# A change to a kernel

A Trainium2 kernel in raw Bass. Each change is traced through the code before it is run; then its result is given, and at the end why.

## The inputs

From the reference program:

~~~python
D_MODEL = 1024
BATCH = 1
SEQ = 2048
DEPTH = 2
CHUNK = 64
Q_BLOCK = 128
ROPE_THETA = 10000.0
EPS = 1e-6
DIFF_HEADS = 4
DIFF_HEAD_DIM = 64
DIFF_V_DIM = 2 * DIFF_HEAD_DIM
DIFF_QK = DIFF_HEADS * 2 * DIFF_HEAD_DIM
DIFF_WIDTH = DIFF_HEADS * DIFF_V_DIM
POOL_WINDOWS = (2, 4, 8, 16)
POOL_GROUPS = len(POOL_WINDOWS)
POOL_WIDTH = D_MODEL // 2
POOL_GROUP_DIM = POOL_WIDTH // POOL_GROUPS
AB_WIDTH = DIFF_WIDTH + POOL_WIDTH
AB_IN = 2 * DIFF_QK + DIFF_WIDTH + POOL_WIDTH + AB_WIDTH
SWA_HEADS = 16
SWA_KV_HEADS = 2
SWA_GROUP = SWA_HEADS // SWA_KV_HEADS
SWA_HEAD_DIM = 64
SWA_WIDTH = SWA_HEADS * SWA_HEAD_DIM
SWA_KV = SWA_KV_HEADS * SWA_HEAD_DIM
SWA_WINDOW = 128
WINDOW_CHUNKS = SWA_WINDOW // CHUNK
C_IN = SWA_WIDTH + 2 * SWA_KV + SWA_WIDTH
N_EVEN = (DEPTH + 1) // 2
N_ODD = DEPTH // 2
kernel_name = "hybrid_diffattn_pool_swa_sandwich"
_drawn_inputs = setup_inputs
def setup_inputs(seed: int = 0) -> dict:
    key = jax.random.key(seed)
    ks = jax.random.split(key, 12)
    f32 = jnp.float32
    nrm = lambda k, shape, s: jax.random.normal(k, shape, f32) * s
    return {
        "x": nrm(ks[0], (BATCH, SEQ, D_MODEL), 1.0),
        "norm_pre": 1.0 + nrm(ks[1], (DEPTH, D_MODEL), 0.05),
        "norm_post": 1.0 + nrm(ks[2], (DEPTH, D_MODEL), 0.05),
        "ab_w_in": nrm(ks[3], (N_EVEN, D_MODEL, AB_IN), D_MODEL ** -0.5),
        "ab_w_out": nrm(ks[4], (N_EVEN, AB_WIDTH, D_MODEL), AB_WIDTH ** -0.5),
        "diff_lambda": nrm(ks[5], (N_EVEN, 4, DIFF_HEAD_DIM), 0.1),
        "diff_subln": 1.0 + nrm(ks[6], (N_EVEN, DIFF_V_DIM), 0.05),
        "pool_w": nrm(ks[7], (N_EVEN, POOL_GROUPS, POOL_GROUP_DIM, POOL_GROUP_DIM), POOL_GROUP_DIM ** -0.5),
        "pool_scale": 1.0 + nrm(ks[8], (N_EVEN, POOL_WIDTH), 0.1),
        "c_w_in": nrm(ks[9], (N_ODD, D_MODEL, C_IN), D_MODEL ** -0.5),
        "c_w_out": nrm(ks[10], (N_ODD, SWA_WIDTH, D_MODEL), SWA_WIDTH ** -0.5),
        "c_sinks": nrm(ks[11], (N_ODD, SWA_HEADS), 0.5),
    }
def setup_inputs(seed=0):
    import zlib
    import numpy as np
    out = dict(_drawn_inputs(seed))
    spreads = {}
    factors = {'c_sinks': 8.0}
    for name, (base, spread) in spreads.items():
        noise = np.random.default_rng([zlib.crc32(name.encode()), seed]).standard_normal(out[name].shape)
        drawn = base * np.exp(spread * noise) if base else spread * noise
        out[name] = __import__('jax').numpy.asarray(drawn.astype(out[name].dtype))
    for name, factor in factors.items():
        out[name] = (out[name] * factor).astype(out[name].dtype)
    return out
~~~

## The kernel

This version passes the check below. Parts that the changes do not touch are left out, as marked.

~~~python
from contextlib import ExitStack
import numpy as np
import concourse.bass as bass
from concourse import mybir
F32 = mybir.dt.float32
F32R = mybir.dt.float32r
ALU = mybir.AluOpType
ACT = mybir.ActivationFunctionType
AX = mybir.AxisListType
P = 128
SEQ = 2048
DM = 1024
KT = DM // P
TT = SEQ // P
# ... lines 15 to 19 left out
HD = 64
# ... lines 21 to 55 left out
def phase_constants(nc, c, a):
    with ExitStack() as ctx:
# ... lines 58 to 91 left out
        def _(dve):
# ... lines 93 to 95 left out
            dve.tensor_tensor(lam_prod[:], lam_in[:, 0:4:2], lam_in[:, 1:4:2], ALU.mult).then_inc(step, 1)
            dve.wait_ge(step, 1)
            dve.reduce_sum(lam_sum[:], lam_prod[:], AX.X).then_inc(step, 1)
            dve.tensor_scalar(c.subln[:], subln_in[:], 1.0 - LAMBDA_INIT, None, ALU.mult)
# ... lines 100 to 108 left out
def norm_and_transpose(nc, c, src, gain, hn_hi, hn_lo):
    with ExitStack() as ctx:
        def sb(name, shape, dt=F32):
            return ctx.enter_context(nc.sbuf_tensor(name, shape, dt))
        def sem(name):
            return c.semaphore(nc, ctx, (name))
# ... lines 115 to 125 left out
        scaled = [sem(f"x_scaled{b}") for b in range(2)]
# ... lines 127 to 130 left out
        tiles = src.rearrange("(t p) d -> t p d", p=P)
# ... lines 132 to 136 left out
        def _(sp):
            sp.dma_start(g[:], bcast_row(gain, DM)).then_inc(g_loaded, 16)
            for b in range(2):
                sp.dma_start(x[b][:], tiles[b]).then_inc(x_loaded[b], 16)
            with sp.Fori(0, TT // 2 - 1) as i:
                for b in range(2):
                    sp.wait_ge(scaled[b], i + 1)
                    sp.dma_start(x[b][:], tiles[2 * i + 2 + b]).then_inc(x_loaded[b], 16)
        @block.scalar
        def _(act):
# ... lines 147 to 165 left out
            last = TT // 2 - 1
            stats(1, last, 4 * last + 2)
            evacuate(0, last, 2 * last)
            evacuate(1, last, 2 * last + 1)
        @block.vector
        def _(dve):
            def scale(b, i):
                dve.wait_ge(rstd_ready[b], i + 1)
                dve.wait_ge(turned[b], i + 1)
                dve.scalar_tensor_tensor(xs[b][:], x[b][:], rstd[b][:], g[:], ALU.mult, ALU.mult
                                         ).then_inc(scaled[b], 1)
# ... lines 177 to 184 left out
            dve.scalar_tensor_tensor(xs[0][:], x[0][:], rstd[0][:], g[:], ALU.mult, ALU.mult).then_inc(scaled[0], 1)
            dve.wait_ge(rstd_ready[1], 1)
            dve.scalar_tensor_tensor(xs[1][:], x[1][:], rstd[1][:], g[:], ALU.mult, ALU.mult).then_inc(scaled[1], 1)
            with dve.Fori(0, TT // 2 - 1) as i:
                for b in range(2):
                    evacuate(b, i, 2 * i + b)
                    dve.wait_ge(rstd_ready[b], i + 2)
                    dve.scalar_tensor_tensor(xs[b][:], x[b][:], rstd[b][:], g[:], ALU.mult, ALU.mult
                                             ).then_inc(scaled[b], 1)
            last = TT // 2 - 1
            for b in range(2):
                evacuate(b, last, 2 * last + b)
        @block.tensor
        def _(pe):
            def turn(b, i):
                pe.wait_ge(scaled[b], i + 1)
# ... lines 201 to 210 left out
def in_projection(nc, name, c, w, hn_hi, hn_lo, parts, out, load=None):
    groups = sum(2 * n for n, _, _ in parts)
    w_groups = w.rearrange("(k p) n -> p k n", p=P)
    with ExitStack() as ctx:
        def sb(nm, shape, dt=F32):
            return ctx.enter_context(nc.sbuf_tensor(f"{name}_{nm}", shape, dt))
        def sem(nm):
            return c.semaphore(nc, ctx, (f"{name}_{nm}"))
# ... lines 219 to 235 left out
        def walk(eng, step, first=0):
            done, ropes = 0, 0
            for at, (pairs, even, odd) in enumerate(parts):
                looped = pairs - 1 if at == len(parts) - 1 else pairs
                turned = [kind in ("query", "rope") for kind in (even, odd)]
                per = sum(turned)
                def pair(i, last):
                    for b, kind in enumerate((even, odd)):
                        m = done // 2 + i
                        r = ropes + per * i + (b if turned[0] else 0)
                        step(2 * m + b, m, b, r, kind, last)
# ... lines 247 to 256 left out
        def _(sp):
# ... lines 258 to 272 left out
            def step(n, m, b, r, kind, last):
                if not last:
# ... lines 275 to 286 left out
        def _(act):
# ... lines 288 to 296 left out
            def step(n, m, b, r, kind, last):
# ... lines 298 to 300 left out
                        act.wait_ge(stored[s], 16 * (n + 1))
                        act.activation(stage[s][:], c.bank[4 * b + s][:],
                                       ACT.Silu if kind == "silu" else ACT.Copy).then_inc(bank_free[b], 1)
                if not last:
                    act.wait_ge(product[b], 4 * m + 4)
                    split(m + 1, b)
            walk(act, step)
        @block.gpsimd
        def _(pool):
            pool.sem_inc(roped, 2)
            def split(m, b):
                pool.wait_ge(hi_ready[b], m + 1)
                pool.tensor_tensor(w_lo[b][:], w_raw[b][:], w_hi[b][:].bitcast(F32), ALU.subtract
                                   ).then_inc(lo_ready[b], 1)
            split(0, 0)
            split(0, 1)
            def step(n, m, b, r, kind, last):
                if kind in ("query", "rope"):
                    for s in range(NSB):
                        pool.wait_ge(bank_free[b], 4 * m + s + 5)
                        pool.wait_ge(stored[s], 16 * (n + 1))
                        pool.tensor_tensor(stage[s][:], direct[s % 2][:], rotated[s % 2][:], ALU.add
                                           ).then_inc(roped, 1)
                if not last:
                    split(m + 1, b)
            walk(pool, step)
        @block.vector
        def _(dve):
            dve.wait_ge(tables, 32)
            def step(n, m, b, r, kind, last):
                if kind not in ("query", "rope"):
                    return
                for s in range(NSB):
                    dve.wait_ge(product[b], 4 * m + s + 1)
                    dve.wait_ge(roped, 4 * r + s + 1)
                    bank = c.bank[4 * b + s]
                    tok = slice(s * SB, (s + 1) * SB)
                    factor = HD ** -0.5 if kind == "query" else 1.0
                    dve.scalar_tensor_tensor(direct[s % 2][:], bank[:], factor, cos[:, tok], ALU.mult, ALU.mult)
                    for src, dst in ((0, 32), (32, 0), (64, 96), (96, 64)):
                        rot = dve.scalar_tensor_tensor(rotated[s % 2][dst:dst + 32, :], bank[src:src + 32, :], factor,
                                                       sin[src:src + 32, tok], ALU.mult, ALU.mult)
                    rot.then_inc(bank_free[b], 1)
            walk(dve, step)
        @block.tensor
        def _(pe):
            def step(n, m, b, r, kind, last):
                pe.wait_ge(lo_ready[b], m + 1)
                for s in range(NSB):
                    pe.wait_ge(bank_free[b], 4 * m + s + 1)
                    tok = slice(s * SB, (s + 1) * SB)
                    for k in range(KT):
                        bank = c.bank[4 * b + s][:]
                        pe.matmul(bank, w_hi[b][:, k], hn_hi[:, k, tok], start=(k == 0), stop=False)
                        pe.matmul(bank, w_hi[b][:, k], hn_lo[:, k, tok], start=False, stop=False)
                        mm = pe.matmul(bank, w_lo[b][:, k], hn_hi[:, k, tok], start=False, stop=(k == KT - 1))
                    mm.then_inc(product[b], 1)
            if load is not None:
                for s in range(NSB):
                    pe.wait_ge(hn_loaded[s], 64)
            walk(pe, step)
def differential_attention(nc, c, proj, o_out):
    CH = 512
    STEPS = 2 * TT // 2
    UNITS = 2 * TT
    def chunks(u):
        keys = (u % TT + 1) * P
# ... lines 368 to 373 stand in the diff
    for u in range(UNITS + 2):
        if u % 2 == 1 and u // 2 + 1 < STEPS:
            turn_of["v", u // 2 + 1] = turns
            turns += 1
        if u >= 2:
            for n in range(len(chunks(u - 2))):
                turn_of[u - 2, n] = turns
                turns += 1
    with ExitStack() as ctx:
        def sb(name, shape, dt=F32):
            return ctx.enter_context(nc.sbuf_tensor("da_" + name, shape, dt))
        def sem(name):
            return c.semaphore(nc, ctx, ("da_" + name))
        raw_k = [sb(f"raw_k{r}", [P, 2, 2 * P]) for r in range(2)]
        raw_q = [sb(f"raw_q{r}", [P, 2, 2 * P]) for r in range(2)]
        raw_v = [sb(f"raw_v{r}", [P, 2 * P]) for r in range(2)]
        k_stack = [sb(f"k_stack{h}", [P, 2, SEQ], F32R) for h in range(2)]
        k_take = [sb(f"k_take{r}", [P, 2, 2 * P]) for r in range(2)]
        q_hi = [sb(f"q_hi{r}", [P, 2, 2 * P], F32R) for r in range(2)]
        q_lo = [sb(f"q_lo{r}", [P, 2, 2 * P], F32R) for r in range(2)]
        v_hi = [sb(f"v_hi{h}", [P, TT, P], F32R) for h in range(2)]
        v_lo = [sb(f"v_lo{h}", [P, TT, P], F32R) for h in range(2)]
        probs = [sb(f"probs{r}", [P, 2, SEQ]) for r in range(3)]
        wt_hi = [sb(f"wt_hi{r}", [P, TT, 2 * P], F32R) for r in range(2)]
        wt_lo = [sb(f"wt_lo{r}", [P, TT, 2 * P], F32R) for r in range(2)]
        o_stage = [sb(f"o_stage{r}", [P, 2 * P]) for r in range(2)]
        neg_max = [sb(f"neg_max{r}", [P, 2, 4]) for r in range(2)]
        sums = [sb(f"sums{r}", [P, 2, 4]) for r in range(2)]
        least = [sb(f"least{r}", [P, 2]) for r in range(2)]
        shift = [sb(f"shift{r}", [P, 2, 4]) for r in range(2)]
        factor = [sb(f"factor{r}", [P, 2, 4]) for r in range(2)]
        part = [sb(f"part{r}", [P, 2, 4]) for r in range(2)]
        total = [sb(f"total{r}", [P, 2]) for r in range(2)]
        inverse = [sb(f"inverse{r}", [P, 2]) for r in range(2)]
        weight = [sb(f"weight{r}", [P, 2, 4]) for r in range(2)]
        raw_loaded = [sem(f"raw_loaded{r}") for r in range(2)]
        split_hi = sem("split_hi")
        split_lo = sem("split_lo")
        scores = sem("scores")
        maxed = sem("maxed")
        exped = sem("exped")
        shifted = sem("shifted")
        factored = sem("factored")
# ... lines 417 to 422 stand in the diff
        turned_lo = sem("turned_lo")
        output = sem("output")
        staged = sem("staged")
        stored = [sem(f"stored{r}") for r in range(2)]
        sp_passed, pool_passed = sem("sp_passed"), sem("pool_passed")
        block = ctx.enter_context(nc.Block())
        s_bank, t_bank, o_bank = c.bank[0:4], c.bank[4:6], c.bank[6:8]
        LOADS = 80
        STATS = sum(3 if len(chunks(u)) > 1 else 1 for u in range(UNITS))
        stat_base = [sum(3 if len(chunks(v)) > 1 else 1 for v in range(u)) for u in range(UNITS + 1)]
        long_units = [u for u in range(UNITS) if len(chunks(u)) > 1]
        @block.sync
        def _(sp):
            for r in range(2):
                sp.sem_inc(stored[r], 16)
            with sp.Fori(0, 2) as i:
                def load(g):
                    h, j, r = g // 8, g % 8, g % 2
                    tok = slice(j * 2 * P, (j + 1) * 2 * P)
                    head = 2 * i + h
                    for half in range(2):
                        rows = slice(half * HD, (half + 1) * HD)
                        for dst, first in ((raw_k, G0["k"]), (raw_q, G0["q"])):
                            sp.dma_start(dst[r][rows], proj[first + head].rearrange("(m p) t -> p m t", m=2)[:, :, tok]
                                         ).then_inc(raw_loaded[r], 16)
                    sp.dma_start(raw_v[r][:], proj[G0["v"] + head, :, tok]).then_inc(raw_loaded[r], 16)
                def store(g):
                    h, j = g // 8, g % 8
                    sp.wait_ge(staged, STEPS * i + g + 1)
                    sp.sem_inc(sp_passed, 1)
                    sp.dma_start(o_out[2 * i + h, :, j * 2 * P:(j + 1) * 2 * P], o_stage[g % 2][:]
                                 ).then_inc(stored[g % 2], 16)
                load(0)
                load(1)
                for g in range(2, STEPS + 4):
                    if g < STEPS:
                        sp.wait_ge(split_lo, STEPS * i + g - 1)
                        sp.sem_inc(sp_passed, 1)
                        sp.wait_ge(turned, turns * i + turn_of["v", g - 2] + 1)
                        sp.sem_inc(sp_passed, 1)
                        load(g)
                    if g >= 4:
                        store(g - 4)
            for r in range(2):
                sp.wait_ge(stored[r], 16 * (STEPS + 1))
        @block.gpsimd
        def _(pool):
            with pool.Fori(0, 2) as i:
                def split(g):
                    h, j, r = g // 8, g % 8, g % 2
                    tok = slice(j * 2 * P, (j + 1) * 2 * P)
                    pool.wait_ge(split_hi, STEPS * i + g + 1)
                    pool.tensor_tensor(q_lo[r][:], raw_q[r][:], q_hi[r][:].bitcast(F32), ALU.subtract)
                    pool.tensor_tensor(k_stack[h][:, :, tok], raw_k[r][:], k_take[r][:], ALU.subtract
                                       ).then_inc(split_lo, 1)
                split(0)
                for u in range(UNITS + 1):
                    if u % 2 == 1 and u // 2 + 1 < STEPS:
                        split(u // 2 + 1)
                    if u >= 1:
                        v = u - 1
# ... lines 484 to 492 stand in the diff
            with act.Fori(0, 2) as i:
                def split(g):
                    h, j, r = g // 8, g % 8, g % 2
                    tok = slice(j * 2 * P, (j + 1) * 2 * P)
                    act.wait_ge(raw_loaded[r], LOADS * (STEPS // 2) * i + LOADS * (g // 2 + 1))
                    if g >= 2:
                        act.wait_ge(scores, 2 * CHUNKS * i + 2 * chunk_base[2 * g - 2])
                    act.activation(q_hi[r][:], raw_q[r][:], ACT.Copy)
                    act.activation(k_take[r][:].bitcast(F32R), raw_k[r][:], ACT.Copy, scale=c.lower[:]).then_inc(split_hi, 1)
                def values_hi(g):
                    t = turn_of["v", g]
                    act.wait_ge(turned, turns * i + t + 1)
                    act.activation(v_hi[g // 8][:, 2 * (g % 8):2 * (g % 8) + 2, :],
                                   t_bank[t % 2][:, 0:2 * P].rearrange("p (k n) -> p k n", n=P), ACT.Copy
                                   ).then_inc(turned_hi, 1)
                def factors(u):
                    if len(chunks(u)) > 1:
                        act.wait_ge(shifted, len(long_units) * i + long_units.index(u) + 1)
                        act.activation(factor[u % 2][:, :, 0:len(chunks(u))], shift[u % 2][:, :, 0:len(chunks(u))],
                                       ACT.Exp).then_inc(factored, 1)
                def exponentials(u, n):
                    at, keys = chunks(u)[n]
                    for m in range(2):
                        s = 2 * (chunk_base[u] + n) + m
                        if n == 0 and m == 0 and u >= 3:
                            last = len(chunks(u - 3)) - 1
                            act.wait_ge(turned, turns * i + turn_of[u - 3, last] + 1)
                        act.wait_ge(maxed, 2 * CHUNKS * i + s + 1)
                        act.activation(probs[u % 3][:, m, at:at + keys], s_bank[s % 4][:, 0:keys], ACT.Exp,
                                       bias=neg_max[u % 2][:, m, n:n + 1], accum_out=sums[u % 2][:, m, n:n + 1]
                                       ).then_inc(exped, 1)
                def weights_hi(u, n):
                    at, keys = chunks(u)[n]
                    t = turn_of[u, n]
                    if n == 0 and u % 2 == 0 and u >= 4:
                        act.wait_ge(output, STEPS * i + u // 2 - 1)
                    act.wait_ge(turned, turns * i + t + 1)
                    act.activation(wt_hi[u // 2 % 2][:, at // P:(at + keys) // P, (u % 2) * P:(u % 2 + 1) * P],
                                   t_bank[t % 2][:, 0:keys].rearrange("p (k n) -> p k n", n=P), ACT.Copy
                                   ).then_inc(turned_hi, 1)
                def take_output(g):
                    act.wait_ge(output, STEPS * i + g + 1)
                    act.wait_ge(stored[g % 2], 16 * (STEPS // 2) * i + 16 * (g // 2 + 1))
                    act.activation(o_stage[g % 2][:], o_bank[g % 2][:, 0:2 * P], ACT.Copy).then_inc(staged, 1)
                split(0)
                values_hi(0)
                for u in range(UNITS + 2):
# ... lines 540 to 554 stand in the diff
            with dve.Fori(0, 2) as i:
                def values_lo(g):
                    t = turn_of["v", g]
                    tiles = slice(2 * (g % 8), 2 * (g % 8) + 2)
                    dve.wait_ge(turned_hi, turns * i + t + 1)
                    dve.tensor_tensor(v_lo[g // 8][:, tiles, :], t_bank[t % 2][:, 0:2 * P].rearrange("p (k n) -> p k n", n=P),
                                      v_hi[g // 8][:, tiles, :].bitcast(F32), ALU.subtract).then_inc(turned_lo, 1)
                def chain(ins, u, n):
                    ins.then_inc(stat, 1)
                    dve.wait_ge(stat, STATS * i + stat_base[u] + n)
                def weights(u):
                    r, k = u % 2, len(chunks(u))
                    dve.wait_ge(exped, 2 * CHUNKS * i + 2 * chunk_base[u + 1])
                    if k > 1:
                        dve.wait_ge(factored, len(long_units) * i + long_units.index(u) + 1)
                        for m in range(2):
                            both = dve.tensor_tensor_reduce(out=part[r][:, m, 0:k], in0=factor[r][:, m, 0:k],
                                                            in1=sums[r][:, m, 0:k], scale=1.0, scalar=0.0, op0=ALU.mult,
                                                            op1=ALU.add, accum_out=total[r][:, m:m + 1])
                        both.then_inc(stat, 1)
                    yield
                    if k > 1:
                        dve.wait_ge(stat, STATS * i + stat_base[u] + 2)
                        dve.reciprocal(inverse[r][:], total[r][:]).then_inc(stat, 1)
                    else:
                        dve.reciprocal(inverse[r][:], sums[r][:, :, 0]).then_inc(stat, 1)
                    yield
                    dve.wait_ge(stat, STATS * i + stat_base[u] + (3 if k > 1 else 1))
                    if k > 1:
                        for m in range(2):
                            w = dve.tensor_scalar(weight[r][:, m, 0:k], factor[r][:, m, 0:k], inverse[r][:, m:m + 1],
                                                  c.lam[:, m:m + 1], ALU.mult, ALU.mult)
                    else:
                        w = dve.tensor_tensor(weight[r][:, :, 0], inverse[r][:], c.lam[:], ALU.mult)
                    w.then_inc(weighted, 1)
                    yield
                def maxima(u, n):
                    at, keys = chunks(u)[n]
                    for m in range(2):
                        s = 2 * (chunk_base[u] + n) + m
                        dve.wait_ge(scores, 2 * CHUNKS * i + s + 1)
                        dve.tensor_reduce(neg_max[u % 2][:, m, n:n + 1], s_bank[s % 4][:, 0:keys], AX.X, ALU.max,
                                          negate=True).then_inc(maxed, 1)
                def shifts(u):
                    r, k = u % 2, len(chunks(u))
                    if k > 1:
                        dve.wait_ge(maxed, 2 * CHUNKS * i + 2 * chunk_base[u + 1])
                        chain(dve.tensor_reduce(least[r][:], neg_max[r][:, :, 0:k], AX.X, ALU.min), u, 1)
                        dve.tensor_tensor(shift[r][:, :, 0:k], least[r][:].unsqueeze(2).to_broadcast([P, 2, k]),
# ... lines 604 to 612 stand in the diff
                def weights_lo(u, n):
                    at, keys = chunks(u)[n]
                    t = turn_of[u, n]
                    where = (slice(None), slice(at // P, (at + keys) // P), slice((u % 2) * P, (u % 2 + 1) * P))
                    dve.wait_ge(turned_hi, turns * i + t + 1)
                    dve.tensor_tensor(wt_lo[u // 2 % 2][where], t_bank[t % 2][:, 0:keys].rearrange("p (k n) -> p k n", n=P),
                                      wt_hi[u // 2 % 2][where].bitcast(F32), ALU.subtract).then_inc(turned_lo, 1)
                values_lo(0)
                for u in range(UNITS + 2):
# ... lines 622 to 628 stand in the diff
                    if u >= 2:
# ... lines 630 to 640 stand in the diff
        @block.tensor
        def _(pe):
            with pe.Fori(0, 2) as i:
                def turn_bank(t):
                    if t >= 2:
                        pe.wait_ge(turned_lo, turns * i + t - 1)
                def turn_values(g):
                    t = turn_of["v", g]
                    pe.wait_ge(raw_loaded[g % 2], LOADS * (STEPS // 2) * i + LOADS * (g // 2 + 1))
                    turn_bank(t)
                    for k in range(2):
                        tr = pe.transpose(t_bank[t % 2][:, k * P:(k + 1) * P], raw_v[g % 2][:, k * P:(k + 1) * P], c.ident[:])
                    tr.then_inc(turned, 1)
                def score(u, n):
                    h, g = u // TT, u // 2
                    at, keys = chunks(u)[n]
                    queries = slice((u % 2) * P, (u % 2 + 1) * P)
                    if n == 0 and u % 2 == 0:
                        pe.wait_ge(split_lo, STEPS * i + g + 1)
                    for m in range(2):
                        s = 2 * (chunk_base[u] + n) + m
                        if s >= 4:
                            pe.wait_ge(exped, 2 * CHUNKS * i + s - 3)
                        bank = s_bank[s % 4]
                        keys_moving = k_stack[h][:, m, at:at + keys]
                        pe.matmul(bank[:, 0:keys], q_hi[g % 2][:, m, queries], keys_moving, start=True, stop=False)
                        if at + keys == (u % TT + 1) * P:
                            pe.matmul(bank[:, keys - HD:keys], c.mask_q[:], c.mask_k[:], start=False, stop=False)
                        pe.matmul(bank[:, 0:keys], q_lo[g % 2][:, m, queries], keys_moving, start=False, stop=True
                                  ).then_inc(scores, 1)
# ... lines 671 to 696 stand in the diff
                        turn_values(u // 2 + 1)
                    for n in range(4):
                        if u >= 2 and n < len(chunks(u - 2)):
# ... lines 700 to 708 stand in the diff
    with ExitStack() as ctx:
        def sb(name, shape, dt=F32):
            return ctx.enter_context(nc.sbuf_tensor("pl_" + name, shape, dt))
        def sem(name):
            return c.semaphore(nc, ctx, ("pl_" + name))
        u = [sb(f"u{r}", [P, PAD + SEQ]) for r in range(2)]
        run = [sb(f"run{r}", [P, PAD + SEQ]) for r in range(2)]
        diff = [sb(f"diff{r}", [P, SEQ]) for r in range(2)]
        d_hi = [sb(f"d_hi{r}", [P, SEQ], F32R) for r in range(2)]
        d_lo = [sb(f"d_lo{r}", [P, SEQ], F32R) for r in range(2)]
        w_raw, w_hi, w_lo = sb("w_raw", [P, NGR, P]), sb("w_hi", [P, NGR, P], F32R), sb("w_lo", [P, NGR, P], F32R)
        edges = sb("edges", [P, NGR, 16])
        stage = [sb(f"stage{r}", [P, SB]) for r in range(4)]
        cleared, consts = sem("cleared"), sem("consts")
        u_loaded = [sem(f"u_loaded{r}") for r in range(2)]
        chained, differed = sem("chained"), sem("differed")
        hi_ready, lo_ready = sem("hi_ready"), sem("lo_ready")
        w_hi_ready, w_lo_ready = sem("w_hi_ready"), sem("w_lo_ready")
        product, staged = sem("product"), sem("staged")
        stored = [sem(f"stored{r}") for r in range(4)]
        block = ctx.enter_context(nc.Block())
        @block.sync
        def _(sp):
            sp.dma_start(w_raw[:], w.rearrange("g c d -> c g d")).then_inc(consts, 16)
            sp.dma_start(edges[:], edge).then_inc(consts, 16)
            for g in range(NGR):
                if g >= 2:
                    sp.wait_ge(differed, g - 1)
                sp.dma_start(u[g % 2][:, PAD:], proj[G0["u"] + g]).then_inc(u_loaded[g % 2], 16)
            for g in range(NGR):
                for s in range(NSB):
                    sp.wait_ge(staged, NSB * g + s + 1)
                    sp.dma_start(b_out[g, :, s * SB:(s + 1) * SB], stage[s][:]).then_inc(stored[s], 16)
            for s in range(NSB):
                sp.wait_ge(stored[s], 16 * NGR)
        @block.gpsimd
        def _(pool):
            for r in range(2):
                pool.memset(u[r][:, 0:PAD], 0.0)
                pool.memset(run[r][:, 0:PAD], 0.0).then_inc(cleared, 1)
            pool.wait_ge(w_hi_ready, 1)
            pool.tensor_tensor(w_lo[:], w_raw[:], w_hi[:].bitcast(F32), ALU.subtract).then_inc(w_lo_ready, 1)
            for g in range(NGR):
                pool.wait_ge(hi_ready, g + 1)
                pool.tensor_tensor(d_lo[g % 2][:], diff[g % 2][:], d_hi[g % 2][:].bitcast(F32), ALU.subtract
                                   ).then_inc(lo_ready, 1)
        @block.vector
        def _(dve):
            steps = 0
            def chain(ins):
                nonlocal steps
                steps += 1
                ins.then_inc(chained, 1)
                dve.wait_ge(chained, steps)
            dve.wait_ge(cleared, 2)
            dve.wait_ge(consts, 32)
            for g, win in enumerate(WINDOWS):
                token = u[g % 2]
                dve.wait_ge(u_loaded[g % 2], 16 * (g // 2 + 1))
                src, span = token, 1
                for r in range(win.bit_length() - 1):
                    dst = run[r % 2]
                    chain(dve.tensor_tensor(dst[:, PAD:], src[:, PAD:], src[:, PAD - span:PAD + SEQ - span], ALU.add))
                    src, span = dst, 2 * span
                if g >= 2:
                    dve.wait_ge(lo_ready, g - 1)
                chain(dve.scalar_tensor_tensor(diff[g % 2][:], src[:, PAD:], 1.0 / win, token[:, PAD:],
                                               ALU.mult, ALU.subtract))
                chain(dve.tensor_tensor(diff[g % 2][:, 0:16], src[:, PAD:PAD + 16], edges[:, g, :], ALU.mult))
# ... lines 778 to 780 left out
        def _(act):
            act.wait_ge(consts, 32)
            act.activation(w_hi[:], w_raw[:], ACT.Copy).then_inc(w_hi_ready, 1)
            def take(g):
                for s in range(NSB):
# ... lines 786 to 788 left out
                    act.activation(stage[s][:], c.bank[4 * (g % 2) + s][:], ACT.Copy, scale=c.pool_scale[:, g:g + 1]
                                   ).then_inc(staged, 1)
# ... lines 791 to 799 left out
        def _(pe):
            pe.wait_ge(w_lo_ready, 1)
            for g in range(NGR):
                pe.wait_ge(lo_ready, g + 1)
                for s in range(NSB):
                    if g >= 2:
                        pe.wait_ge(staged, NSB * (g - 2) + s + 1)
# ... lines 807 to 812 left out
def output_projection(nc, c, name, w, y_in, x_in, gain_post, h_out, heads=None, gain_pre=None, hn_out=None):
# ... lines 814 to 817 left out
    with ExitStack() as ctx:
        def sb(nm, shape, dt=F32):
            return ctx.enter_context(nc.sbuf_tensor(f"{name}_{nm}", shape, dt))
        def sem(nm):
            return c.semaphore(nc, ctx, (f"{name}_{nm}"))
# ... lines 823 to 939 left out
        def _(pool):
# ... lines 941 to 943 left out
            def b_side(s, p, loads):
                if heads:
                    pool.wait_ge(y_loaded[p], Y_LOADS * loads)
                    pool.tensor_tensor(y[p][:, b_rows], y[p][:, b_rows], gate[p][:, b_rows], ALU.mult
                                       ).then_inc(b_gated, 1)
            def o_side(s, p):
                if heads:
                    pool.wait_ge(normed, s + 1)
                    pool.tensor_tensor(y[p][:, o_rows], y[p][:, o_rows], gate[p][:, o_rows], ALU.mult
# ... lines 953 to 956 left out
            def residual(t, q, loads):
                pool.wait_ge(x_loaded[q], 16 * loads)
                pool.wait_ge(post_done, t + 1)
                pool.tensor_tensor(h[q][:], h[q][:], x[q][:], ALU.add).then_inc(h_ready, 1)
# ... lines 961 to 1048 left out
        def _(dve):
            dve.wait_ge(gains_loaded, 32 if hn_out is not None else 16)
            def subln(s, p):
                if heads:
                    dve.wait_ge(rms_ready, s + 1)
                    dve.scalar_tensor_tensor(flat(y[p][:, o_rows]), flat(y[p][:, o_rows]), c.subln[:], flat(rms[:]),
                                             ALU.mult, ALU.mult).then_inc(normed, 1)
# ... lines 1056 to 1059 left out
            def post(t, q, stores):
                dve.wait_ge(sums, 2 * t + 2)
                dve.tensor_tensor(ss[q][:, 2:3], ss[q][:, 0:1], ss[q][:, 1:2], ALU.add).then_inc(sum_ready, 1)
                dve.wait_ge(h_stored[q], 16 * stores)
                dve.wait_ge(post_ready, t + 1)
                for m in range(2):
                    cols = slice(m * SB, (m + 1) * SB)
                    z = dve.scalar_tensor_tensor(h[q][:, cols], y_bank[2 * q + m][:], rstd[q][:, 0:1], g_post[:, cols],
                                                 ALU.mult, ALU.mult)
                z.then_inc(post_done, 1)
            def pre(t, q):
                if hn_out is not None:
                    dve.wait_ge(pre_ready, t + 1)
                    dve.scalar_tensor_tensor(xs[:], h[q][:], rstd[q][:, 1:2], g_pre[:], ALU.mult, ALU.mult
# ... lines 1074 to 1102 left out
        def _(pe):
# ... lines 1104 to 1111 left out
            def multiply(t, p, q, m):
                bank = y_bank[2 * q + m][:]
                tok, cols = slice(q * P, (q + 1) * P), slice(m * SB, (m + 1) * SB)
                for k in range(KT):
                    pe.matmul(bank, y_hi[p][:, k, tok], w_hi[:, k, cols], start=(k == 0), stop=False)
                    pe.matmul(bank, y_hi[p][:, k, tok], w_lo[:, k, cols], start=False, stop=False)
                    mm = pe.matmul(bank, y_lo[p][:, k, tok], w_hi[:, k, cols], start=False, stop=(k == KT - 1))
                if m == 1:
                    mm.then_inc(product, 1)
# ... lines 1121 to 1147 left out
def sliding_window_attention(nc, c, proj, y_out):
    BT = 256
    BLOCKS = SEQ // BT
    PER = 8
    BATCHES = BLOCKS * PER
    UN = 4
# ... lines 1154 to 1156 left out
    with ExitStack() as ctx:
        def sb(name, shape, dt=F32):
            return ctx.enter_context(nc.sbuf_tensor("sw_" + name, shape, dt))
        def sem(name):
            return c.semaphore(nc, ctx, ("sw_" + name))
# ... lines 1162 to 1172 left out
        probs = [sb(f"probs{r}", [P, UN, P]) for r in range(4)]
# ... lines 1174 to 1189 left out
        totalled, inverted, weighted = sem("totalled"), sem("inverted"), sem("weighted")
        turned, turned_hi, turned_lo = sem("turned"), sem("turned_hi"), sem("turned_lo")
# ... lines 1192 to 1201 left out
        def passes(eng, slot, drain=None):
            def run(i, first, last):
                for p in range(2):
                    for j in range(PER):
                        def lacks(back=0, ahead=0):
                            return (first and PER * p + j < back) or (last and p + ahead > 1)
# ... lines 1208 to 1214 left out
        def before(p, j, n):
            at = PER * p + j - n
            return (at // PER) % 2, at % PER
        @block.sync
        def _(sp):
            for p in range(2):
                sp.sem_inc(stored[p], 16)
            def load(B, p, first=False):
                skip = HD if first else 0
                tok = bass.ds(B * BT, BT)
                window = slice(0, BT) if first else bass.ds(B * BT - HD, KEEP)
# ... lines 1226 to 1239 left out
            load(0, 0, first=True)
# ... lines 1241 to 1259 left out
        def _(pool):
# ... lines 1261 to 1271 left out
            def normalize(b, r):
                pool.wait_ge(inverted, b + 1)
                pool.tensor_tensor(probs[r][:], probs[r][:], inverse[r][:].unsqueeze(2).to_broadcast([P, UN, P]),
                                   ALU.mult).then_inc(weighted, 1)
# ... lines 1276 to 1288 left out
        def _(act):
# ... lines 1290 to 1299 left out
            def exponentials(b, p, j):
                r = j % 4
                act.wait_ge(floored, b + 1)
                for u in range(UN):
                    act.activation(probs[r][:, u], s_bank[r][:, u * P:(u + 1) * P], ACT.Exp, bias=neg_max[r][:, u:u + 1],
# ... lines 1305 to 1331 left out
        def _(dve):
            for half in range(2):
                rows = slice(half * HD, (half + 1) * HD)
                dve.tensor_copy(sink[rows], c.sinks[rows].rearrange("p (k u m) -> p k u m", k=2, m=2)[:, :, :, half])
                dve.tensor_scalar(neg_sink[rows], c.sinks[rows].rearrange("p (k u m) -> p k u m", k=2, m=2)[:, :, :, half],
                                  -1.0, None, ALU.mult).then_inc(sinks_ready, 1)
# ... lines 1338 to 1345 left out
            def maxima(b, j):
# ... lines 1347 to 1353 left out
                dve.tensor_tensor(shift[r][:], sink[:, kv], neg_max[r][:], ALU.add).then_inc(floored, 1)
            def inverses(b, r):
                dve.wait_ge(exped, b + 1)
                dve.tensor_tensor(total[r][:], sums[r][:], sink_exp[r][:], ALU.add).then_inc(totalled, 1)
                dve.wait_ge(totalled, b + 1)
                dve.reciprocal(inverse[r][:], total[r][:]).then_inc(inverted, 1)
            def weights_lo(b, r):
                dve.wait_ge(turned_hi, b + 1)
                dve.tensor_tensor(wt_lo[r][:], t_bank[r][:], wt_hi[r][:].bitcast(F32), ALU.subtract).then_inc(turned_lo, 1)
            def take(b, p, j, B_loads, stores):
# ... lines 1364 to 1368 left out
                for half in range(2):
                    rows = slice(half * HD, (half + 1) * HD)
                    groups = slice(UN * kv, UN * kv + UN)
                    last = dve.tensor_tensor(y[p][rows, groups, tok],
                                             o_bank[rows].rearrange("p (u m q) -> p u m q", u=UN, m=2)[:, :, half],
                                             gate[p][rows, groups, tok], ALU.mult)
                last.then_inc(gated, 1)
# ... lines 1376 to 1396 left out
        def _(pe):
# ... lines 1398 to 1405 left out
            def score(b, p, j, B, first, lacks):
# ... lines 1407 to 1412 left out
                keys = k_stack[p][:, kv, n * HD:n * HD + P]
                for u in range(UN):
                    bank = s_bank[r][:, u * P:(u + 1) * P]
                    heads = slice(8 * kv + 2 * u, 8 * kv + 2 * u + 2)
                    pe.matmul(bank, q_hi[p][:, n, heads], keys, start=True, stop=False)
                    if first:
                        pe.matmul(bank[:, 0:HD], c.mask_all[:], c.mask_k[:], start=False, stop=False)
                    mm = pe.matmul(bank, q_lo[p][:, n, heads], keys, start=False, stop=True)
                mm.then_inc(scores, 1)
            def turn_weights(b, j, lacks):
                if not lacks(back=4):
                    pe.wait_ge(turned_lo, b - 1)
                pe.wait_ge(weighted, b + 1)
                for u in range(UN):
                    tr = pe.transpose(t_bank[j % 2][:, u * P:(u + 1) * P], probs[j % 4][:, u], c.ident[:])
                tr.then_inc(turned, 1)
            def values(b, p, j, lacks):
                n, kv, r = j // 2, j % 2, j % 2
                if not lacks(back=4):
                    pe.wait_ge(gated, b)
                pe.wait_ge(turned_lo, b + 1)
                pe.matmul(o_bank[:], v_hi[p][:, n, kv], wt_hi[r][:], start=True, stop=False)
                pe.matmul(o_bank[:], v_hi[p][:, n, kv], wt_lo[r][:], start=False, stop=False)
                pe.matmul(o_bank[:], v_lo[p][:, n, kv], wt_hi[r][:], start=False, stop=True).then_inc(product, 1)
            pe.wait_ge(cleared, 2)
            turn_values(0, 0, 1)
            def slot(i, p, j, b, lacks):
# ... lines 1440 to 1447 left out
                if not lacks(back=3):
                    pb, jb = before(p, j, 3)
                    values(b - 3, pb, jb, lacks)
            def drain():
                none = lambda back=0, ahead=0: False
                turn_weights(BATCHES - 2, 6, none)
                values(BATCHES - 3, 1, 5, none)
                turn_weights(BATCHES - 1, 7, none)
                values(BATCHES - 2, 1, 6, none)
                values(BATCHES - 1, 1, 7, none)
            passes(pe, slot, drain)
def build(nc, a, out):
# ... lines 1460 to 1468 left out
    with ExitStack() as ctx:
        def sb(name, shape, dt=F32):
            return ctx.enter_context(nc.sbuf_tensor(name, shape, dt))
        c.bank = [ctx.enter_context(nc.psum_tensor(f"bank{i}", [P, SB], F32)) for i in range(8)]
# ... lines 1473 to 1477 left out
        with ExitStack() as layer:
            hn_hi = layer.enter_context(nc.sbuf_tensor("hn0_hi", [P, KT, SEQ], F32R))
# ... lines 1480 to 1487 left out
        with ExitStack() as layer:
            hn_hi = layer.enter_context(nc.sbuf_tensor("hn1_hi", [P, KT, SEQ], F32R))
# ... lines 1490 to 1509 left out
~~~

## The check

Each version is built for the chip and then run in the instruction-level simulator with its race detector on. The run must end, and the outputs must be finite and agree with the reference within bounds. A version can fail by a data race, a semaphore race, a deadlock, NaN or inf, wrong values, a read of memory that it has not written, or a refusal by the build. The simulator fills memory that was never written with NaN and refuses most reads of bytes that still belong to an earlier tile.

## Change 1, to the kernel above

~~~diff
--- before.py
+++ after.py
@@ -368,6 +368,8 @@
         return [(at, min(CH, keys - at)) for at in range(0, keys, CH)]
     chunk_base = [sum(len(chunks(v)) for v in range(u)) for u in range(UNITS + 1)]
     CHUNKS = chunk_base[UNITS]
+    every = [(u, n) for u in range(UNITS) for n in range(len(chunks(u)))]
+    by_pool, by_vector = every[0::2], every[1::2]
     turn_of, turns = {}, 0
     turn_of["v", 0] = turns
     turns += 1
@@ -417,6 +419,8 @@
         stat = sem("stat")
         weighted = sem("weighted")
         second = sem("second")
+        both_scaled = sem("both_scaled")
+        pool_joined = sem("pool_joined")
         joined = sem("joined")
         turned = sem("turned")
         turned_hi = sem("turned_hi")
@@ -484,9 +488,16 @@
                         pool.wait_ge(weighted, UNITS * i + v + 1)
                         pool.sem_inc(pool_passed, 1)
                         for n, (at, keys) in enumerate(chunks(v)):
-                            span = probs[v % 3][:, 1, at:at + keys]
-                            pool.tensor_scalar(span, span, weight[v % 2][:, 1, n:n + 1], 1.0, ALU.mult, ALU.mult
-                                               ).then_inc(second, 1)
+                            first, other = probs[v % 3][:, 0, at:at + keys], probs[v % 3][:, 1, at:at + keys]
+                            scaled = pool.tensor_scalar(other, other, weight[v % 2][:, 1, n:n + 1], 1.0, ALU.mult, ALU.mult)
+                            if (v, n) in by_vector:
+                                scaled.then_inc(second, 1)
+                            else:
+                                pool.tensor_scalar(first, first, weight[v % 2][:, 0, n:n + 1], 1.0, ALU.mult, ALU.mult
+                                                   ).then_inc(both_scaled, 1)
+                                k = by_pool.index((v, n))
+                                pool.wait_ge(both_scaled, len(by_pool) * i + k + 1)
+                                pool.tensor_tensor(first, first, other, ALU.add).then_inc(pool_joined, 1)
         @block.scalar
         def _(act):
             act.preload_act_table_set("natural_log_exp_and_others")
@@ -540,15 +551,16 @@
                     if u % 2 == 1 and u // 2 + 1 < STEPS:
                         split(u // 2 + 1)
                         values_hi(u // 2 + 1)
-                    if 1 <= u <= UNITS:
-                        factors(u - 1)
                     for n in range(4):
                         if u >= 2 and n < len(chunks(u - 2)):
                             weights_hi(u - 2, n)
+                        if 1 <= u <= UNITS and n == 0:
+                            factors(u - 1)
                         if u < UNITS and n < len(chunks(u)):
                             exponentials(u, n)
-                    if u % 2 == 1 and u >= 5:
-                        take_output((u - 5) // 2)
+                        if u % 2 == 0 and u >= 6 and n == 0:
+                            take_output((u - 6) // 2)
+                take_output(STEPS - 2)
                 take_output(STEPS - 1)
         @block.vector
         def _(dve):
@@ -604,9 +616,8 @@
                                           neg_max[r][:, :, 0:k], ALU.subtract).then_inc(shifted, 1)
                 def join(u, n):
                     at, keys = chunks(u)[n]
-                    if n == 0:
-                        dve.wait_ge(weighted, UNITS * i + u + 1)
-                    dve.wait_ge(second, CHUNKS * i + chunk_base[u] + n + 1)
+                    k = by_vector.index((u, n))
+                    dve.wait_ge(second, len(by_vector) * i + k + 1)
                     first, other = probs[u % 3][:, 0, at:at + keys], probs[u % 3][:, 1, at:at + keys]
                     dve.scalar_tensor_tensor(first, first, weight[u % 2][:, 0, n:n + 1], other, ALU.mult, ALU.add
                                              ).then_inc(joined, 1)
@@ -622,7 +633,6 @@
                     if u % 2 == 1 and u // 2 + 1 < STEPS:
                         values_lo(u // 2 + 1)
                     steps = weights(u - 1) if 1 <= u <= UNITS else iter(())
-                    next(steps, None)
                     if u < UNITS:
                         maxima(u, 0)
                     next(steps, None)
@@ -630,11 +640,13 @@
                         weights_lo(u - 2, 0)
                     next(steps, None)
                     for n in range(4):
+                        if n == 1:
+                            next(steps, None)
                         if n > 0 and u < UNITS and n < len(chunks(u)):
                             maxima(u, n)
                         if n > 0 and u >= 2 and n < len(chunks(u - 2)):
                             weights_lo(u - 2, n)
-                        if 1 <= u <= UNITS and n < len(chunks(u - 1)):
+                        if (u - 1, n) in by_vector:
                             join(u - 1, n)
                     if u < UNITS:
                         shifts(u)
@@ -671,26 +683,31 @@
                 def turn_weights(u, n):
                     at, keys = chunks(u)[n]
                     t = turn_of[u, n]
-                    pe.wait_ge(joined, CHUNKS * i + chunk_base[u] + n + 1)
+                    if (u, n) in by_vector:
+                        pe.wait_ge(joined, len(by_vector) * i + by_vector.index((u, n)) + 1)
+                    else:
+                        pe.wait_ge(pool_joined, len(by_pool) * i + by_pool.index((u, n)) + 1)
                     turn_bank(t)
                     for k in range(keys // P):
                         tr = pe.transpose(t_bank[t % 2][:, k * P:(k + 1) * P],
                                           probs[u % 3][:, 0, at + k * P:at + (k + 1) * P], c.ident[:])
                     tr.then_inc(turned, 1)
-                def values(g):
+                def values(g, part, parts):
                     h, j, r = g // 8, g % 8, g % 2
-                    if g >= 2:
-                        pe.wait_ge(staged, STEPS * i + g - 1)
-                    last = turn_of[2 * g + 1, len(chunks(2 * g + 1)) - 1]
-                    pe.wait_ge(turned_lo, turns * i + last + 1)
+                    if part == 0:
+                        if g >= 2:
+                            pe.wait_ge(staged, STEPS * i + g - 1)
+                        last = turn_of[2 * g + 1, len(chunks(2 * g + 1)) - 1]
+                        pe.wait_ge(turned_lo, turns * i + last + 1)
                     tiles = 2 * j + 2
-                    for k in range(tiles):
+                    for k in range(part * tiles // parts, (part + 1) * tiles // parts):
                         q = slice(P if k == tiles - 1 else 0, 2 * P)
                         out = o_bank[r][:, q]
                         pe.matmul(out, v_hi[h][:, k], wt_hi[r][:, k, q], start=(k == 0), stop=False)
                         pe.matmul(out, v_hi[h][:, k], wt_lo[r][:, k, q], start=False, stop=False)
                         mm = pe.matmul(out, v_lo[h][:, k], wt_hi[r][:, k, q], start=False, stop=(k == tiles - 1))
-                    mm.then_inc(output, 1)
+                    if part == parts - 1:
+                        mm.then_inc(output, 1)
                 turn_values(0)
                 for u in range(UNITS + 2):
                     if u % 2 == 1 and u // 2 + 1 < STEPS:
@@ -700,9 +717,9 @@
                             turn_weights(u - 2, n)
                         if u < UNITS and n < len(chunks(u)):
                             score(u, n)
-                    if u % 2 == 0 and u >= 4:
-                        values((u - 4) // 2)
-                values(STEPS - 1)
+                        if u >= 4:
+                            values((u - 4) // 2, 4 * (u % 2) + n, 8)
+                values(STEPS - 1, 0, 1)
 def pooling(nc, c, proj, w, edge, b_out):
     PAD = 16
     NGR = len(WINDOWS)
~~~

### Trace

1. Hunks in order.
 - Setup: `every`, `by_pool = every[0::2]`, `by_vector = every[1::2]`.
 - Semaphores: `both_scaled`, `pool_joined` are added.
 - Pool: scales map 1 of every chunk. Vector-owned chunks raise `second`. For pool-owned chunks it also scales map 0, waits on `both_scaled`, adds in place and raises `pool_joined`.
 - Scalar: `factors(u - 1)` moves behind `weights_hi(u - 2, 0)`, and `take_output` moves to even u >= 6, n == 0, with two calls at the tail.
 - Vector `join`: drops the `weighted` wait and counts `second` over `by_vector`.
 - Vector loop: one `next(steps, None)` before `maxima(u, 0)` is removed, one is added at `n == 1`, and `join` runs for vector-owned chunks only.
 - Tensor: `turn_weights` picks `joined` or `pool_joined`. `values` is cut into eight parts over two values of u.

2. Ownership by numbers. TT = 16 and UNITS = 32. `chunks(u)` has keys = (u % 16 + 1) * 128 in steps of 512, so units 0 to 3 have one chunk, 4 to 7 two, 8 to 11 three and 12 to 15 four. That gives 40 per head and CHUNKS = 80. `every` begins (0,0), (1,0), (2,0), (3,0), (4,0), (4,1). So `by_pool` holds (0,0), (2,0), (4,0)... and `by_vector` holds (1,0), (3,0), (4,1)..., 40 each. The totals in `len(by_pool) * i` and `len(by_vector) * i` match the increments per trip.

3. Pool's new sequence on (0,0). It waits `weighted >= 1`, scales `other` with no increment, scales `first` raising `both_scaled` to 1, waits for 1, then adds. Does the wait cover the scale of `other`? Completion of a Pool instruction requires all eight cores, and each core takes its instructions in order, so the completion of the later scale implies the earlier one on every core. The operands are SBUF only, so no PSUM rule is touched. Pool's read of map 0 follows `weighted`, which follows `dve.wait_ge(exped, ...)`. This closes.

4. `join` without its `weighted` wait. `weight` is written by Vector and read by a later Vector instruction, and the DRAIN alone does not make that safe. Here `second` for (u,n) is raised by Pool only after `pool.wait_ge(weighted, UNITS * i + v + 1)`, so the value has landed when `second` is met. The data order holds. Whether `second` can be met at all depends on where Vector issues the write of `weight`.

5. Place of the three generator parts. `weights(u)` runs, up to its three yields: part 1 (wait `exped`, products for long units), part 2 (reciprocal), part 3 (`w.then_inc(weighted, 1)`). The old loop had three `next` calls, all before `for n`. The new loop has one after `maxima(u, 0)`, one after `weights_lo(u - 2, 0)`, and the third inside:
 `if n == 1: next(steps, None)`.
 So part 3 now issues at n = 1, after everything of n = 0. What of n = 0 could need it? The line `if (u - 1, n) in by_vector: join(u - 1, n)` runs at n = 0 too.

6. First trips by hand, i = 0.
 - u = 0: `steps` is empty. `maxima(0,0)`. (-1,0) is not in `by_vector`.
 - u = 1: `steps = weights(0)`. `maxima(1,0)`, then part 1 waits `exped >= 2`, part 2 takes the reciprocal. At n = 0, (0,0) belongs to Pool, so no join. At n = 1, part 3 raises `weighted` to 1. Pool passes its wait for v = 0 and raises `pool_joined` to 1.
 - u = 2: `steps = weights(1)`. `maxima(2,0)`. Part 1 waits `exped >= 4`, met by Scalar's `exponentials(1,0)`. `weights_lo(0,0)` waits on `turned_hi`, which comes through `pool_joined`, Tensor's transpose and Scalar's copy. Part 2 issues the reciprocal for unit 1. At n = 0, (1,0) is `by_vector[0]`, so `join(1,0)` issues `dve.wait_ge(second, 1)`.

7. Who raises `second` to 1? Only Pool's `scaled.then_inc(second, 1)`, whose first vector-owned chunk is (1,0) under v = 1. Before it stands `pool.wait_ge(weighted, 2)`. `weighted` is at 1. Its only increment is `w.then_inc(weighted, 1)` in part 3, and part 3 for unit 1 stands on Vector's queue behind the wait of step 6. Vector waits for Pool and Pool waits for Vector. Nothing else raises either semaphore, so the cycle depends on no timing.

8. Is some line between these hidden? The loop body is shown whole: two hunks plus the printed `if u >= 2:`. No third `next` stands before `for n`, so the count of two in step 5 stands.

9. Can something else fail before u = 2? Moving part 1 behind `maxima(u, 0)` delays the `exped` wait past a write of `neg_max[u % 2]`. Its last Scalar reader is unit u - 2, whose `exped` was awaited in trip u - 1 by `weights(u - 2)`, so the write is ordered. `sums[u % 2]` is rewritten by Scalar only after `maxed` of unit u, which follows Vector's reads of unit u - 2 from trip u - 1.

10. Tensor's parts. For g = 0, tiles = 2: part 3 covers range(0, 1) and part 7 covers range(1, 2), so `mm` exists where `output` is raised, and start and stop each fall once. Empty parts emit no matmul. g = 0 to 14 run over u = 4 to 33 and `values(STEPS - 1, 0, 1)` takes 15. Parts of one g stay in `o_bank[g % 2]`, while scores and transposes use other banks, so no foreign `start` clears the group's bits.

11. Scalar's take. At u = 6 it waits `output >= 1`, raised by Tensor at u = 5, n = 3; `weights_hi(4, 0)` at u = 6 needs the same count. The last loop take is g = 13 at u = 32, and the tail takes 14 and 15. Tensor's `staged` wait for g = 2 at u = 8 needs take 0 at u = 6. No cycle arises there.

12. Weighing. The counts, the split of `values` and the moved takes hold in the trace. The placement of the third `next` does not: `join(1, 0)` at u = 2, n = 0 waits on a Pool increment that needs Vector's own later instruction. It is met in the first trip of the head loop on every schedule, with no earlier race or bad read found. The forecast is that the run stops in a deadlock between Vector and Pool, with Scalar, Tensor and the store queue starved behind them.

Verdict before the run: it deadlocks (chance of passing: 2 in 100).

### Result

The version deadlocked.

~~~text
DeadlockException: Deadlock detected!
simulate(): machine quiescent with 7 timeline(s) still parked — deadlock:
  Core 0: PL waits for DVE, DVE waits for PL.
  The program has branches, so an instruction said to be still to come may never run.
  Core 0: PL is stuck at I-2953 (EventSemaphore, just before kernel.py:492): da_weighted (Sem148) is 1 and must be >= 2. DVE I-4821 (TensorTensor, kernel.py:600) adds 1 on each pass of its loop, and DVE is stuck in that loop at I-4841; 31 more instructions would add to it.
  Core 0: DVE is stuck at I-4841 (TensorScalarPtr, kernel.py:622): da_second (Sem149) is 0 and must be >= 1. PL I-2954 (TensorScalarPtr, kernel.py:492) would add 1, but comes 1 instruction after I-2953, where PL is stuck; 39 more instructions would add to it.
  Core 0: SP is stuck at I-2558 (EventSemaphore, just after kernel.py:452): da_split_lo (Sem141) is 2 and must be >= 3. PL I-2930 (TensorTensor, kernel.py:480) adds 1 on each pass of its loop, and PL is stuck in that loop at I-2953; 15 more instructions would add to it.
  Core 0: PE is stuck at I-6606 (RegisterAlu, just before kernel.py:692): da_joined (Sem152) is 0 and must be >= 1. DVE I-4841 (TensorScalarPtr, kernel.py:622) would add 1, but DVE is stuck at it; 39 more instructions would add to it.
  Core 0: ACT is stuck at I-3491 (Activation, kernel.py:541): da_turned (Sem153) is 4 and must be >= 5. PE I-6547 (Matmult, kernel.py:664) adds 1 on each pass of its loop, and PE is stuck in that loop at I-6606; 95 more instructions would add to it.
~~~

## Trying a fix

Step 7 found this: PL waits for `da_weighted` >= 2, which part 3 of `weights(1)` raises behind DVE's `join(1, 0)`, parked on `da_second` >= 1. A repair must issue part 3 before the join of n = 0; `if n == 1:` is the faulty placement.

~~~diff
--- before.py
+++ after.py
@@ -641,5 +641,5 @@
                     next(steps, None)
                     for n in range(4):
-                        if n == 1:
+                        if n == 0:
                             next(steps, None)
                         if n > 0 and u < UNITS and n < len(chunks(u)):
~~~

Part 3 waits only on `stat` increments already issued by Vector, so it raises `weighted` before any join of that unit, and Pool can then raise `second`. The remaining risk is reuse of `weight[v % 2]`, since Vector no longer joins every chunk; the `weights_lo(v, n)` waits of trip v + 2 follow Pool's reads, before the rewrite in trip v + 3. Counts stay unchanged. A race hidden behind the early deadlock remains possible but unlikely. Chance of passing: 88 in 100.

The patched version passed the check.

The run confirms that the deadlock is gone and that the checker finds no later fault in this program; the patched version was not run on a chip. The patch cures the fault and adds no wait. It gives up only the placement of part 3 behind the `join` of n = 0; the split of chunks between Pool and Vector and the later `factors` stay. A `next(steps, None)` just before `for n in range(4):` would issue the same order.

## Why change 1 failed

The deciding rule comes from the code: an increment must not sit later on an in-order queue than a wait that depends on it. In the kernel before the change, all three `next` calls stood before `for n in range(4)`, which protected every `join`. The Trainium skill's page on the PSUM partial sum buffer describes the queues of Vector and GpSimd as strict FIFO, so a chip would hang too (not run).

The trace in hindsight. The forecast was right. Steps 5 to 7 decided it and hold: the placement of the third `next`, the walk through u = 2, and the closed cycle. The failing run stopped too early to test the later parts of steps 9 to 11. The patched version keeps those lines and passed as a whole, which fits them without testing any one alone. Recounted: 40 chunks per owner, `output` for g = 0 raised at u = 5, n = 3, and the last take inside the loop g = 13 at u = 32. No verdict rested on a left-out line.

To carry over. When a producer's steps are interleaved with other work in a loop, run the first trip that has a consumer and check that no wait on that queue needs another engine's increment that itself depends on a step issued later on the same queue.
